# A change to a kernel

A Trainium2 kernel in Tile. Each change is traced through the code before it is run; then its result is given, and at the end why.

## The inputs

From the reference program:

~~~python
D_MODEL = 1024
BATCH = 1
SEQ = 1024
DEPTH = 1
SSD_EXPAND = 2
D_INNER = SSD_EXPAND * D_MODEL
SSD_HEAD_DIM = 64
SSD_HEADS = D_INNER // SSD_HEAD_DIM
SSD_GROUPS = 4
SSD_HEADS_PER_GROUP = SSD_HEADS // SSD_GROUPS
SSD_STATE = 128
SSD_CONV = 4
SSD_CHUNK = 128
SSD_CONV_DIM = D_INNER + 2 * SSD_GROUPS * SSD_STATE
MLA_HEADS = 16
MLA_Q_LORA = 256
MLA_KV_LORA = 128
MLA_NOPE = 64
MLA_ROPE = 32
MLA_QK_DIM = MLA_NOPE + MLA_ROPE
MLA_V_DIM = 64
MLA_WIDTH = MLA_HEADS * MLA_V_DIM
ROPE_THETA = 10000.0
ATTN_Q_BLOCK = 128
D_FF = 2816
FFN_CONV = 3
NORM_EPS = 1e-6
OFF_Z = D_INNER
OFF_XBC = OFF_Z + SSD_CONV_DIM
OFF_DT = OFF_XBC + SSD_HEADS
OFF_QA = OFF_DT + MLA_Q_LORA
OFF_KVA = OFF_QA + MLA_KV_LORA
OFF_KR = OFF_KVA + MLA_ROPE
IN_COLS = OFF_KR + 2 * D_MODEL
kernel_name = "hybrid_ssd_mla_gated_convffn"
~~~

The reference program's inputs, by name, type and shape:

~~~text
x: float32 [1, 1024, 1024]
norm_mix_g: float32 [1, 1024]
w_in: float32 [1, 1024, 7616]
conv_ssd_w: float32 [1, 4, 3072]
conv_ssd_b: float32 [1, 3072]
dt_bias: float32 [1, 32]
a_log: float32 [1, 32]
d_skip: float32 [1, 32]
ssd_norm_g: float32 [1, 2048]
w_ssd_proj: float32 [1, 2048, 1024]
q_a_norm_g: float32 [1, 256]
w_uq: float32 [1, 256, 1536]
kv_a_norm_g: float32 [1, 128]
w_ukv: float32 [1, 128, 2048]
q_norm_g: float32 [1, 96]
k_norm_g: float32 [1, 96]
w_mla_proj: float32 [1, 1024, 1024]
gate_b: float32 [1, 2048]
w_o: float32 [1, 1024, 1024]
norm_ffn_g: float32 [1, 1024]
w_up: float32 [1, 1024, 5632]
conv_ffn_w: float32 [1, 3, 5632]
conv_ffn_b: float32 [1, 5632]
w_down: float32 [1, 2816, 1024]
~~~

## The kernel

This version passes the check below. Parts that the changes do not touch are left out, as marked.

~~~python
from contextlib import ExitStack
import numpy as np
import concourse.bass as bass
import concourse.tile as tile
from concourse import mybir
from concourse._compat import with_exitstack
F32 = mybir.dt.float32
F32R = mybir.dt.float32r
I32 = mybir.dt.int32
AF = mybir.ActivationFunctionType
ALU = mybir.AluOpType
AX = mybir.AxisListType
PSUM = bass.MemoryType.PSUM
P = 128
T = 1024
NT = T // P
D = 1024
KD = D // P
EPS = 1e-6
NEG = -1.0e30
HEADS = 32
GROUPS = 4
MH = 16
FFT = 22
QSCALE = 96.0 ** -0.5
CG_MIX = 0
# ... lines 27 to 39 left out
CG_ALOG = CG_DTB + 32
CG_QR = CG_ALOG + 32
CG_KR = CG_QR + 32
NCOL = CG_KR + 32
CC_ID = 0
CC_TRI = CC_ID + 128
# ... lines 46 to 51 stand in the diff
    nc = tc.nc
    V, S, G, PE = nc.vector, nc.scalar, nc.gpsimd, nc.tensor
    const = ctx.enter_context(tc.tile_pool(name="const", bufs=1))
    dram = ctx.enter_context(tc.tile_pool(name="dram", bufs=1, space=bass.MemoryType.DRAM))
    wpool = ctx.enter_context(tc.tile_pool(name="wpool", bufs=2))
    lt = ctx.enter_context(tc.tile_pool(name="lt", bufs=3))
    hp = ctx.enter_context(tc.tile_pool(name="hp", bufs=16))
    pl = ctx.enter_context(tc.tile_pool(name="pl", bufs=2, space=PSUM))
    ac_d = dram.tile([HEADS, T], F32, name="ac_d")
    at_d = dram.tile([D, T], F32, name="at_d")
    y_d = dram.tile([2 * D, T], F32, name="y_d")
    z_d = dram.tile([2 * D, T], F32, name="z_d")
    g_d = dram.tile([2 * D, T], F32, name="g_d")
    m_d = dram.tile([D, T], F32, name="m_d")
    x2_d = dram.tile([T, D], F32, name="x2_d")
    def show(name, ap):
        if dump is not None and name in dump:
            nc.sync.dma_start(out=dump[name], in_=ap)
    cl = const.tile([P, NCOL], F32, name="cl")
    cn = const.tile([P, NCON], F32, name="cn")
    nc.scalar.dma_start(out=cn, in_=cons[:, 0:NCON])
    nc.scalar.dma_start(out=cl, in_=cols)
    ident = cn[:, CC_ID:CC_ID + 128]
    tri = cn[:, CC_TRI:CC_TRI + 128]
    ones = cn[:, CC_ONE:CC_ONE + 128]
    hgb = const.tile([P, 16], F32, name="hgb")
    hds = const.tile([P, 16], F32, name="hds")
# ... lines 79 to 85 stand in the diff
    def hs_(half):
        return slice(half * 512, half * 512 + 512)
    def rsqrt_mean(dst, ss, n):
        w = dst.shape[1]
        v = const.tile([P, 32], F32, name="rsv", bufs=1)[:, 0:w]
        a = const.tile([P, 32], F32, name="rsa", bufs=1)[:, 0:w]
        V.tensor_scalar(v, ss, 1.0 / n, EPS, op0=ALU.mult, op1=ALU.add)
        V.tensor_scalar(dst.bitcast(I32), v.bitcast(I32), 1, None, op0=ALU.logical_shift_right)
        V.tensor_scalar(dst.bitcast(I32), dst.bitcast(I32), -1.0, float(0x5F3759DF), op0=ALU.mult, op1=ALU.add)
        for _ in range(3):
            V.scalar_tensor_tensor(a, dst, -0.5, v, op0=ALU.mult, op1=ALU.mult)
            V.tensor_tensor(a, a, dst, op=ALU.mult)
            V.scalar_tensor_tensor(dst, a, 1.5, dst, op0=ALU.add, op1=ALU.mult)
    def split(raw, hi, lo):
        S.copy(hi, raw)
        V.tensor_sub(lo, raw, hi.bitcast(F32))
    def load_w(src, shape):
        raw = wpool.tile(shape, F32, name="wraw")
        nc.sync.dma_start(out=raw, in_=src)
        hi = wpool.tile(shape, F32R, name="whi")
        lo = wpool.tile(shape, F32R, name="wlo")
        split(raw, hi, lo)
        return hi, lo
    def mm3(ps, a, b, first, last):
        (ah, al), (bh, bl) = a, b
        PE.matmul(ps, lhsT=ah, rhs=bh, start=first, stop=False)
        PE.matmul(ps, lhsT=ah, rhs=bl, start=False, stop=False)
        PE.matmul(ps, lhsT=al, rhs=bh, start=False, stop=last)
    def act_tile():
        return hp.tile([P, 2, 512], F32R, name="h")
    def load_act(src, r0, s):
        raw = lt.tile([P, 512], F32, name="lt")
        nc.sync.dma_start(out=raw, in_=src[r0:r0 + P, s])
# ... lines 119 to 129 stand in the diff
            S.activation(big(), xt, AF.Square, accum_out=ss[:, i:i + 1])
        r = pool.tile([P, 4], F32, name="nr")
        rsqrt_mean(r, ss, D)
        for i, xt in enumerate(tiles):
            V.tensor_scalar(xt, xt, r[:, i:i + 1], None, op0=ALU.mult)
        res = []
        for k in range(KD):
            ps = psp.tile([P, 512], F32, name="tps")
            for i in range(4):
                PE.transpose(ps[:, i * P:(i + 1) * P], tiles[i][:, k * P:(k + 1) * P], ident)
            t = act_tile()
            S.activation(t[:, 0, :], ps, AF.Copy, scale=col(gcol + k))
            V.scalar_tensor_tensor(t[:, 1, :], ps, col(gcol + k), t[:, 0, :].bitcast(F32),
                                   op0=ALU.mult, op1=ALU.subtract)
            res.append(t)
        return res
    V.tensor_scalar(hgb, cl[:, CG_GATEB:CG_GATEB + 16], 0.5, None, op0=ALU.mult)
    V.tensor_scalar(hds, cl[:, CG_DSKIP:CG_DSKIP + 16], 0.5, None, op0=ALU.mult)
    V.tensor_scalar(qg, col(CG_QG), QSCALE, None, op0=ALU.mult)
    mctx = ctx.enter_context(ExitStack())
    mp = mctx.enter_context(tc.tile_pool(name="mp", bufs=1))
    qah = mp.tile([P, 2, T], F32R, name="qah")
    qal = mp.tile([P, 2, T], F32R, name="qal")
    kvh = mp.tile([P, T], F32R, name="kvh")
    kvl = mp.tile([P, T], F32R, name="kvl")
# ... lines 155 to 158 left out
    with tc.tile_pool(name="ap", bufs=2) as apool, tc.tile_pool(name="aps", bufs=4, space=PSUM) as aps:
        for half in range(2):
            tiles = []
            for i in range(4):
                xt = apool.tile([P, D], F32, name="xt", bufs=8)
                r0 = (half * 4 + i) * P
                (nc.sync if i % 2 else nc.scalar).dma_start(out=xt, in_=x[r0:r0 + P, :])
                tiles.append(xt)
            h.append(norm_transpose(tiles, CG_MIX, lambda: apool.tile([P, D], F32, name="junk"), apool, aps))
    def gate_tile(ct):
# ... lines 169 to 175 stand in the diff
    def z_tile(ct):
# ... lines 177 to 192 stand in the diff
        nc.scalar.dma_start(out=tabs, in_=cons[:, NCON:NCON + 256])
        cos = tabs[:, 0:128].rearrange("p (t d) -> p t d", d=16)
        sin = tabs[:, 128:256].rearrange("p (t d) -> p t d", d=16)
        rk = bp.tile([P, 4, NT, 16], F32, name="rk")
        for tab, c0 in ((rq, CG_QR), (rk, CG_KR)):
            g1 = cl[:, c0:c0 + 16].unsqueeze(1).broadcast_to([P, NT, 16])
            g2 = cl[:, c0 + 16:c0 + 32].unsqueeze(1).broadcast_to([P, NT, 16])
            G.tensor_tensor(tab[:, 0], cos, g1, op=ALU.mult)
            G.tensor_tensor(tab[:, 1], sin, g2, op=ALU.mult)
            G.tensor_tensor(tab[:, 2], sin, g1, op=ALU.mult)
            G.tensor_tensor(tab[:, 3], cos, g2, op=ALU.mult)
        ws = []
        for kp in range(4):
            raw = bp.tile([P, 2, 448], F32, name="sraw", bufs=2)
            nc.sync.dma_start(out=raw, in_=w_small[:, 2 * kp:2 * kp + 2, :])
            hi = bp.tile([P, 2, 448], F32R, name="shi", bufs=4)
            lo = bp.tile([P, 2, 448], F32R, name="slo", bufs=4)
            split(raw, hi, lo)
            ws.append((hi, lo))
        sm = bp.tile([P, NT, 448], F32, name="sm")
        for t in range(NT):
            ps = bps.tile([P, 512], F32, name="bl")
            tk = slice((t % 4) * P, (t % 4 + 1) * P)
            for k in range(KD):
                hi, lo = ws[k // 2]
                ht = h[t // 4][k]
                mm3(ps[:, :448], (ht[:, 0, tk], ht[:, 1, tk]), (hi[:, k % 2, :], lo[:, k % 2, :]), k == 0, k == KD - 1)
            S.copy(sm[:, t, :], ps[:, :448])
        show("sm", sm)
        ss = bp.tile([P, 2, NT], F32, name="lss")
        for t in range(NT):
            junk = bp.tile([P, 384], F32, name="ljunk", bufs=2)
            S.activation(junk[:, 0:256], sm[:, t, 32:288], AF.Square, accum_out=ss[:, 0, t:t + 1])
            S.activation(junk[:, 256:384], sm[:, t, 288:416], AF.Square, accum_out=ss[:, 1, t:t + 1])
        rr = bp.tile([P, 2, NT], F32, name="lrr")
        rsqrt_mean(rr[:, 0, :], ss[:, 0, :], 256)
        rsqrt_mean(rr[:, 1, :], ss[:, 1, :], 128)
        V.tensor_tensor(sm[:, :, 32:288], sm[:, :, 32:288],
                        rr[:, 0, :].unsqueeze(2).broadcast_to([P, NT, 256]), op=ALU.mult)
        V.tensor_tensor(sm[:, :, 288:416], sm[:, :, 288:416],
                        rr[:, 1, :].unsqueeze(2).broadcast_to([P, NT, 128]), op=ALU.mult)
        for b in range(3):
            for half in range(2):
                ps = bps.tile([P, 512], F32, name="tps")
                for i in range(4):
                    PE.transpose(ps[:, i * P:(i + 1) * P], sm[:, half * 4 + i, 32 + b * P:32 + (b + 1) * P], ident)
                s = hs_(half)
                dh, dl = (qah[:, b, s], qal[:, b, s]) if b < 2 else (kvh[:, s], kvl[:, s])
                g = col(CG_QA + b)
                S.activation(dh, ps, AF.Copy, scale=g)
                V.scalar_tensor_tensor(dl, ps, g, dh.bitcast(F32), op0=ALU.mult, op1=ALU.subtract)
        kr = sm[:, :, 416:448]
        sq = bp.tile([P, NT, 32], F32, name="krsq")
        V.tensor_tensor(sq, kr, kr, op=ALU.mult)
        V.tensor_reduce(krs, sq, axis=AX.X, op=ALU.add)
        tmp = bp.tile([P, NT, 16], F32, name="krtmp")
        V.tensor_tensor(krr[:, :, 0:16], kr[:, :, 0:16], rk[:, 0], op=ALU.mult)
        V.tensor_tensor(tmp, kr[:, :, 16:32], rk[:, 1], op=ALU.mult)
        V.tensor_tensor(krr[:, :, 0:16], krr[:, :, 0:16], tmp, op=ALU.subtract)
        V.tensor_tensor(krr[:, :, 16:32], kr[:, :, 0:16], rk[:, 2], op=ALU.mult)
        V.tensor_tensor(tmp, kr[:, :, 16:32], rk[:, 3], op=ALU.mult)
        V.tensor_tensor(krr[:, :, 16:32], krr[:, :, 16:32], tmp, op=ALU.add)
        v = bp.tile([P, NT, HEADS], F32, name="dv")
        e = bp.tile([P, NT, HEADS], F32, name="de")
        u = bp.tile([P, NT, HEADS], F32, name="du")
        V.tensor_tensor(v, sm[:, :, 0:32], cl[:, CG_DTB:CG_DTB + 32].unsqueeze(1).broadcast_to([P, NT, 32]),
                        op=ALU.add)
        V.tensor_scalar(e, v, -1.0, None, op0=ALU.mult)
        V.tensor_tensor(e, e, v, op=ALU.min)
        S.activation(e, e, AF.Exp)
        V.tensor_scalar(u, e, 2.0, None, op0=ALU.add)
        V.reciprocal(u, u)
        V.tensor_tensor(e, e, u, op=ALU.mult)
        V.tensor_tensor(u, e, e, op=ALU.mult)
        V.tensor_scalar(dtt, u, 1.0 / 19.0, None, op0=ALU.mult)
        for n in range(17, 1, -2):
            V.scalar_tensor_tensor(dtt, dtt, 1.0 / n, u, op0=ALU.add, op1=ALU.mult)
        V.scalar_tensor_tensor(dtt, dtt, 1.0, e, op0=ALU.add, op1=ALU.mult)
        V.tensor_scalar(v, v, 0.0, None, op0=ALU.max)
        V.scalar_tensor_tensor(dtt, dtt, 2.0, v, op0=ALU.mult, op1=ALU.add)
        show("dtt", dtt)
        ea = bp.tile([P, HEADS], F32, name="ea")
# ... lines 275 to 280 stand in the diff
        ps = bps.tile([P, 512], F32, name="tps")
        PE.matmul(ps[:, 0:256], lhsT=ones, rhs=va, start=True, stop=True)
        tot = bp.tile([P, NT * HEADS], F32, name="tot")
        S.copy(tot, ps[:, 0:256])
        S.activation(cdec.rearrange("p t h -> p (t h)"), tot, AF.Exp)
        V.tensor_tensor(tot, tot, acum.rearrange("p t h -> p (t h)"), op=ALU.subtract)
        S.activation(tot, tot, AF.Exp)
        V.tensor_scalar(dtt, dtt, 0.5, None, op0=ALU.mult)
        V.scalar_tensor_tensor(dte.rearrange("p t h -> p (t h)"), tot, 0.25, dtt.rearrange("p t h -> p (t h)"),
                               op0=ALU.mult, op1=ALU.mult)
        act_ = bp.tile([HEADS, T], F32, name="act_")
        for half in range(2):
            ps = bps.tile([P, 512], F32, name="tps")
            for i in range(4):
# ... lines 295 to 306 stand in the diff
            nc.sync.dma_start(out=wq, in_=w_uq[pr])
            nc.sync.dma_start(out=wk, in_=w_ukv[pr])
            wqh = cp.tile([P, 2, 192], F32R, name="wqh", bufs=1)
            wql = cp.tile([P, 2, 192], F32R, name="wql", bufs=1)
            wkh = cp.tile([P, 256], F32R, name="wkh", bufs=1)
            wkl = cp.tile([P, 256], F32R, name="wkl", bufs=1)
            split(wq, wqh, wql)
# ... lines 314 to 319 stand in the diff
                ps = pst.tile([P, 512], F32, name="pt")
                for k in range(2):
                    mm3(ps[:, 0:192], (qah[:, k, ts_], qal[:, k, ts_]), (wqh[:, k, :], wql[:, k, :]),
                        k == 0, k == 1)
                mm3(ps[:, 192:448], (kvh[:, ts_], kvl[:, ts_]), (wkh, wkl), True, True)
# ... lines 325 to 330 stand in the diff
                sq = sqt[:, 0:384].rearrange("p (t h d) -> p t h d", t=2, h=2)
                S.activation(sq, qk[:, t2, 0:2, :], AF.Square)
                V.tensor_reduce(ss[:, t2, 0:2], sq, axis=AX.X, op=ALU.add)
                sk = sqt[:, 384:640].rearrange("p (t h d) -> p t h d", t=2, h=2)
                S.activation(sk, qk[:, t2, 2:4, 0:64], AF.Square)
                V.tensor_reduce(ss[:, t2, 2:4], sk, axis=AX.X, op=ALU.add)
            V.tensor_tensor(ss[:, :, 2:4], ss[:, :, 2:4], krs.unsqueeze(2).broadcast_to([P, NT, 2]), op=ALU.add)
            rr = cp.tile([P, NT, 4], F32, name="qrr")
            rsqrt_mean(rr.rearrange("p t h -> p (t h)"), ss.rearrange("p t h -> p (t h)"), 96)
            for hd in range(2):
                V.tensor_tensor(qk[:, :, 2 + hd, 0:64], qk[:, :, 2 + hd, 0:64],
                                rr[:, :, 2 + hd:3 + hd].broadcast_to([P, NT, 64]), op=ALU.mult)
                V.tensor_tensor(qk[:, :, 2 + hd, 64:96], krr,
                                rr[:, :, 2 + hd:3 + hd].broadcast_to([P, NT, 32]), op=ALU.mult)
                V.tensor_tensor(qk[:, :, hd, :], qk[:, :, hd, :],
                                rr[:, :, hd:hd + 1].broadcast_to([P, NT, 96]), op=ALU.mult)
                x1 = qk[:, :, hd, 64:80]
                x2 = qk[:, :, hd, 80:96]
                ra = cp.tile([P, NT, 16], F32, name="ra", bufs=1)
                rb = cp.tile([P, NT, 16], F32, name="rb", bufs=1)
                V.tensor_tensor(ra, x1, rq[:, 2], op=ALU.mult)
                V.tensor_tensor(rb, x2, rq[:, 1], op=ALU.mult)
                V.tensor_tensor(x1, x1, rq[:, 0], op=ALU.mult)
# ... lines 354 to 379 stand in the diff
                mm3(ps[:, 0:b - a], (qT[0][:, qs], qT[1][:, qs]), (kT[0][:, a:b], kT[1][:, a:b]), True, True)
                if b == n:
                    V.tensor_tensor_reduce(ps[:, 0:b - a], ps[:, 0:b - a], negw[:, 512 - (b - a):512], 1.0, NEG * 2,
                                           ALU.add, ALU.max, nm[:, 1:2])
                else:
                    V.tensor_reduce(nm[:, 0:1], ps[:, 0:b - a], axis=AX.X, op=ALU.max, negate=True)
                pss_.append(ps)
            if len(parts) == 2:
                V.scalar_tensor_tensor(nm[:, 0:1], nm[:, 1:2], -1.0, nm[:, 0:1], op0=ALU.mult, op1=ALU.min)
            else:
                V.tensor_scalar(nm[:, 0:1], nm[:, 1:2], -1.0, None, op0=ALU.mult)
            p_ = cp.tile([P, T], F32, name="p_")
            l = cp.tile([P, 2], F32, name="l", bufs=4)
            for j, (a, b) in enumerate(parts):
                S.activation(p_[:, a:b], pss_[j][:, 0:b - a], AF.Exp, bias=nm[:, 0:1], accum_out=l[:, j:j + 1])
            if len(parts) == 2:
# ... lines 396 to 403 stand in the diff
                pT = cp.tile([P, 512], F32, name="pT", bufs=4)
                if (i + j) % 2:
                    S.copy(pT[:, 0:b - a], pt[:, 0:b - a])
                else:
# ... lines 408 to 456 stand in the diff
                S.copy(raw[:, 3 + a:3 + a + 512], ps)
                S.activation(c[:, s], ps, AF.Identity, bias=col(CG_CONVB + ct), scale=col(cw + 3))
                for k in range(3):
                    V.scalar_tensor_tensor(c[:, s], raw[:, a + k:a + k + 512], col(cw + k), c[:, s],
                                           op0=ALU.mult, op1=ALU.add)
# ... lines 462 to 469 stand in the diff
            nc.sync.dma_start(out=abc, in_=ac_d[hs, cs].partition_broadcast(P))
# ... lines 471 to 493 stand in the diff
                    hd = 2 * j + e
                    PE.matmul(yp[64 * e:64 * e + 64, j * P:(j + 1) * P], lhsT=xdt[:, hd * 64:(hd + 1) * 64],
                              rhs=seg[:, hd, :], start=True, stop=c == 0)
                if c > 0:
                    for e in range(2):
# ... lines 499 to 529 stand in the diff
                    nc.sync.dma_start(out=zt, in_=z_d[r0:r0 + P, s])
                    V.scalar_tensor_tensor(xs[j][:, s], zt, 0.5, xs[j][:, s], op0=ALU.mult, op1=ALU.mult)
                    if j == 0:
                        S.activation(sqs, xs[j][:, s], AF.Square)
                    else:
# ... lines 535 to 545 stand in the diff
                              start=True, stop=True)
                for j in range(4):
                    V.scalar_tensor_tensor(xs[j][:, s], xs[j][:, s], col(CG_SSDG + 4 * g + j), np_,
# ... lines 549 to 581 stand in the diff
        x2h = []
        for half in range(2):
            s = hs_(half)
            ya = [load_act(y_d, k * P, s) for k in range(16)]
            ms = []
            for ct in range(8):
                gt = ep.tile([P, 512], F32, name="gt")
                nc.scalar.dma_start(out=gt, in_=g_d[ct * P:(ct + 1) * P, s])
                mt = ep.tile([P, 512], F32, name="mt")
                nc.scalar.dma_start(out=mt, in_=m_d[ct * P:(ct + 1) * P, s])
                ps = pl.tile([P, 512], F32, name="lin")
                linear([load_w(w_ssd[ct, 0], [P, KD, P]), load_w(w_ssd[ct, 1], [P, KD, P])], ya, ps)
                V.scalar_tensor_tensor(gt, gt, 1.0, ps, op0=ALU.add, op1=ALU.mult)
                V.tensor_tensor(gt, gt, mt, op=ALU.add)
                m = ep.tile([P, 2, 512], F32R, name="m", bufs=8)
                S.mul(m[:, 0, :], gt, 0.5)
                V.scalar_tensor_tensor(m[:, 1, :], gt, 0.5, m[:, 0, :].bitcast(F32), op0=ALU.mult, op1=ALU.subtract)
                ms.append(m)
            x2s = []
            for i in range(4):
                t_ = ep.tile([P, D], F32, name="x2", bufs=8)
                r0 = (half * 4 + i) * P
                nc.sync.dma_start(out=t_, in_=x[r0:r0 + P, :])
                x2s.append(t_)
            x2h.append(x2s)
            for cq in range(4):
                wo = [load_w(w_o[cq, kp], [P, 4, 256]) for kp in range(2)]
                for i in range(4):
                    ps = psw.tile([P, 512], F32, name="wops")
                    tk = slice(i * P, (i + 1) * P)
# ... lines 612 to 615 left out
                    V.tensor_tensor(x2s[i][:, cq * 256:(cq + 1) * 256], ps[:, 0:256],
                                    x2s[i][:, cq * 256:(cq + 1) * 256], op=ALU.add)
            for i in range(4):
                r0 = (half * 4 + i) * P
                nc.sync.dma_start(out=x2_d[r0:r0 + P, :], in_=x2s[i])
        h2 = [norm_transpose(x2h[half], CG_FFNG, lambda: ep.tile([P, D], F32, name="junk"), ep, eps_)
              for half in range(2)]
    show("x2", x2_d)
    with tc.tile_pool(name="fp", bufs=2) as fp, tc.tile_pool(name="psd", bufs=6, space=PSUM) as psd:
        acts = []
        for j in range(FFT):
            act = fp.tile([P, T], F32, name="act", bufs=FFT)
            acts.append(act)
            for kind in range(2):
                ct = kind * FFT + j
                w = load_w(w_up[ct], [P, KD, P])
                raw = fp.tile([P, T + 2], F32, name="uraw")
                G.memset(raw[:, 0:2], 0.0)
                cw = CG_FW + 3 * ct
                for half in range(2):
                    ps = pl.tile([P, 512], F32, name="lin")
                    linear([w], h2[half], ps)
                    a = half * 512
                    S.copy(raw[:, 2 + a:2 + a + 512], ps)
                    c = act[:, a:a + 512] if kind == 0 else lt.tile([P, 512], F32, name="lt")
                    S.activation(c, ps, AF.Identity, bias=col(CG_FB + ct), scale=col(cw + 2))
                    for k in range(2):
                        V.scalar_tensor_tensor(c, raw[:, a + k:a + k + 512], col(cw + k), c, op0=ALU.mult, op1=ALU.add)
                    if kind == 0:
                        S.activation(c, c, AF.Silu)
                    else:
                        V.tensor_tensor(act[:, a:a + 512], act[:, a:a + 512], c, op=ALU.mult)
            if dump is not None and "act" in dump:
                nc.sync.dma_start(out=dump["act"][:, j, :], in_=act)
        for ch in range(2):
            banks = []
            for t in range(NT):
                if t < 6:
                    bank = psd.tile([P, 512], F32, name="dps")
                else:
                    bank = pl.tile([P, 512], F32, name="lin")
                banks.append(bank)
            ks = []
            for k in range(FFT):
                if k % 2 == 0:
                    wh, wl = load_w(w_down[ch, k // 2], [P, 2, 512])
                hi = hp.tile([P, T], F32R, name="h")
                lo = hp.tile([P, T], F32R, name="h")
                split(acts[k], hi, lo)
                for t in range(NT):
                    tk = slice(t * P, (t + 1) * P)
                    mm3(banks[t], (hi[:, tk], lo[:, tk]), (wh[:, k % 2, :], wl[:, k % 2, :]), k == 0, k == FFT - 1)
            for t in range(NT):
                xr = lt.tile([P, 512], F32, name="lt")
# ... lines 670 to 675 stand in the diff
def _cols(v):
    return v.reshape(-1, P).T
def _layout(inputs):
    a = {n: np.asarray(v) for n, v in inputs.items()}
    f = np.float32
# ... lines 681 to 684 left out
    def qk_col(g):
        return np.concatenate([g[:64], np.ones(64, f)])[:, None]
    def row(v):
        return np.broadcast_to(v[None, :], (P, v.shape[0]))
# ... lines 689 to 707 left out
    ang = np.arange(T, dtype=f)[:, None] * inv[None, :].astype(f)
    r["cons"] = np.ascontiguousarray(np.concatenate([
        np.eye(P, dtype=f),
        (i[:, None] <= i[None, :]).astype(f),
        np.ones((P, P), f),
# ... lines 713 to 724 left out
    r["w_mla"] = _tiles(a["w_mla_proj"][0])
# ... lines 726 to 729 left out
def kernel(**inputs):
# ... lines 731 to 734 left out
    for name, v in _layout(inputs).items():
        arrays[f"in_{name}"] = v
        args.append(nc.dram_tensor(f"in_{name}", v.shape, F32, kind="ExternalInput").ap())
# ... lines 738 to 742 left out
~~~

## The check

Each version is built for the chip and then run in the instruction-level simulator with its race detector on. The run must end, and the outputs must be finite and agree with the reference within bounds. A version can fail by a data race, a semaphore race, a deadlock, NaN or inf, wrong values, a read of memory that it has not written, or a refusal by the build. The simulator fills memory that was never written with NaN and refuses most reads of bytes that still belong to an earlier tile. Tile gives a tile its slot at its first write; tiles of one tag take their slots in the order in which the code first writes them, while other ready work may be reordered; a deadlock over slots is found when the kernel is built.

## Change 1, to the kernel above

~~~diff
--- before.py
+++ after.py
@@ -46,6 +46,9 @@
 CC_ONE = CC_TRI + 128
 NCON = CC_ONE + 128
 CHAIN = 4000
+FILL_S = 0.9
+FILL_T = 0.4
+FILL_D = 4.2
 @with_exitstack
 def tile_hybrid_layer(ctx: ExitStack, tc: tile.TileContext, x, cols, cons, w_main, w_small, w_uq, w_ukv,
                       w_ssd, w_mla, w_o, w_up, w_down, out, dump=None):
@@ -79,7 +82,7 @@
     qg = const.tile([P, 1], F32, name="qg")
     dtt = const.tile([P, NT, HEADS], F32, name="dtt")
     dte = const.tile([P, NT, HEADS], F32, name="dte")
-    acum = const.tile([P, NT, HEADS], F32, name="acum")
+    nacum = const.tile([P, NT, HEADS], F32, name="nacum")
     cdec = const.tile([P, NT, HEADS], F32, name="cdec")
     def col(c):
         return cl[:, c:c + 1]
@@ -119,11 +122,15 @@
         t = act_tile()
         split(raw, t[:, 0, :], t[:, 1, :])
         return t
-    def linear(ws, acts, ps):
+    def linear_steps(ws, acts, ps):
         n = len(acts)
         for k in range(n):
             hi, lo = ws[k // KD]
             mm3(ps, (hi[:, k % KD, :], lo[:, k % KD, :]), (acts[k][:, 0, :], acts[k][:, 1, :]), k == 0, k == n - 1)
+            yield 0.65
+    def linear(ws, acts, ps):
+        for _ in linear_steps(ws, acts, ps):
+            pass
     def norm_transpose(tiles, gcol, big, pool, psp):
         ss = pool.tile([P, 4], F32, name="nss")
         for i, xt in enumerate(tiles):
@@ -169,7 +176,7 @@
         w = load_w(w_main[40 + ct], [P, KD, P])
         for half in range(2):
             ps = pl.tile([P, 512], F32, name="lin")
-            linear([w], h[half], ps)
+            yield from linear_steps([w], h[half], ps)
             gt = lt.tile([P, 512], F32, name="lt")
             S.activation(gt, ps, AF.Tanh, bias=hgb[:, ct:ct + 1], scale=0.5)
             nc.sync.dma_start(out=g_d[ct * P:(ct + 1) * P, hs_(half)], in_=gt)
@@ -177,16 +184,27 @@
         w = load_w(w_main[ct], [P, KD, P])
         for half in range(2):
             ps = pl.tile([P, 512], F32, name="lin")
-            linear([w], h[half], ps)
+            yield from linear_steps([w], h[half], ps)
             zt = lt.tile([P, 512], F32, name="lt")
             S.activation(zt, ps, AF.Tanh, scale=0.5)
             V.scalar_tensor_tensor(zt, zt, 1.0, ps, op0=ALU.add, op1=ALU.mult)
             nc.sync.dma_start(out=z_d[ct * P:(ct + 1) * P, hs_(half)], in_=zt)
-    background = [(gate_tile, c) for c in range(16)] + [(z_tile, c) for c in range(16)]
-    def run_background(n):
-        for _ in range(min(n, len(background))):
-            f, c = background.pop(0)
-            f(c)
+    background = [gate_tile(c) for c in range(16)] + [z_tile(c) for c in range(16)]
+    owed = [0.0]
+    def fill(us):
+        owed[0] += us
+        while owed[0] > 0 and background:
+            t = next(background[0], None)
+            if t is None:
+                background.pop(0)
+            else:
+                owed[0] -= t
+        if not background:
+            owed[0] = 0.0
+    def drain(gens):
+        for g in gens:
+            for _ in g:
+                pass
     with tc.high_priority(offset=CHAIN), tc.tile_pool(name="bp", bufs=1) as bp, \
             tc.tile_pool(name="bps", bufs=3, space=PSUM) as bps:
         tabs = bp.tile([P, 256], F32, name="tabs")
@@ -275,6 +293,7 @@
         S.activation(ea, cl[:, CG_ALOG:CG_ALOG + 32], AF.Exp)
         V.scalar_tensor_tensor(v, dtt, -1.0, ea.unsqueeze(1).broadcast_to([P, NT, 32]), op0=ALU.mult, op1=ALU.mult)
         va = v.rearrange("p t h -> p (t h)")
+        acum = bp.tile([P, NT, HEADS], F32, name="acum")
         ps = bps.tile([P, 512], F32, name="tps")
         PE.matmul(ps[:, 0:256], lhsT=tri, rhs=va, start=True, stop=True)
         S.copy(acum.rearrange("p t h -> p (t h)"), ps[:, 0:256])
@@ -295,12 +314,13 @@
                 PE.transpose(ps[0:32, i * P:(i + 1) * P], acum[:, half * 4 + i, :], ident)
             S.copy(act_[:, hs_(half)], ps[0:32, :])
         nc.sync.dma_start(out=ac_d, in_=act_)
+        V.tensor_scalar(nacum, acum, -1.0, None, op0=ALU.mult)
         show("acum", acum)
     with tc.tile_pool(name="cp", bufs=2) as cp, tc.tile_pool(name="pss", bufs=3, space=PSUM) as pss, \
             tc.tile_pool(name="pst", bufs=2, space=PSUM) as pst, tc.tile_pool(name="psv", bufs=1, space=PSUM) as psv:
         negw = cp.tile([P, 512], F32, name="negw", bufs=1)
         nc.scalar.dma_start(out=negw, in_=cons[:, NCON + 256:NCON + 768])
-        def qkv_pair(pr):
+        def qkv_steps(pr):
             wraw = cp.tile([P, T], F32, name="p_")
             wq = wraw[:, 0:384].rearrange("p (k n) -> p k n", k=2)
             wk = wraw[:, 384:640]
@@ -314,6 +334,7 @@
             split(wk, wkh, wkl)
             qk = cp.tile([P, NT, 4, 96], F32, name="qk", bufs=1)
             vt = cp.tile([P, NT, 128], F32, name="vt")
+            qkv[pr] = (qk, vt)
             ss = cp.tile([P, NT, 4], F32, name="qss")
             for t in range(NT):
                 ts_ = slice(t * P, (t + 1) * P)
@@ -325,6 +346,7 @@
                 S.copy(qk[:, t, 0:2, :], ps[:, 0:192].rearrange("p (h d) -> p h d", d=96))
                 S.copy(qk[:, t, 2:4, 0:64], ps[:, 192:320].rearrange("p (h d) -> p h d", d=64))
                 S.copy(vt[:, t, :], ps[:, 320:448])
+                yield
             for q4 in range(4):
                 t2 = slice(q4 * 2, q4 * 2 + 2)
                 sqt = cp.tile([P, T], F32, name="p_")
@@ -354,26 +376,24 @@
                 V.tensor_tensor(x1, x1, rb, op=ALU.subtract)
                 V.tensor_tensor(x2, x2, rq[:, 3], op=ALU.mult)
                 V.tensor_tensor(x2, x2, ra, op=ALU.add)
-            return qk, vt
-        def qk_transposed(qk, hd, kind):
-            th = cp.tile([96, T], F32R, name=f"{kind}h")
-            tl = cp.tile([96, T], F32R, name=f"{kind}l")
+                yield
+        def qk_transpose(qk, hd, kind, half, th, tl):
             g = (qg if kind == "qT" else col(CG_KG))[0:96]
-            for half in range(2):
-                ps = pst.tile([P, 512], F32, name="pt")
-                for i in range(4):
-                    PE.transpose(ps[0:96, i * P:(i + 1) * P], qk[:, half * 4 + i, hd if kind == "qT" else 2 + hd, :],
-                                 ident)
-                s = hs_(half)
-                S.activation(th[:, s], ps[0:96], AF.Copy, scale=g)
-                V.scalar_tensor_tensor(tl[:, s], ps[0:96], g, th[:, s].bitcast(F32),
-                                       op0=ALU.mult, op1=ALU.subtract)
-            return th, tl
+            ps = pst.tile([P, 512], F32, name="pt")
+            for i in range(4):
+                PE.transpose(ps[0:96, i * P:(i + 1) * P], qk[:, half * 4 + i, hd if kind == "qT" else 2 + hd, :],
+                             ident)
+            s = hs_(half)
+            S.activation(th[:, s], ps[0:96], AF.Copy, scale=g)
+            V.scalar_tensor_tensor(tl[:, s], ps[0:96], g, th[:, s].bitcast(F32), op0=ALU.mult, op1=ALU.subtract)
+        def parts_of(i):
+            n = (i + 1) * P
+            return [(0, min(n, 512))] + ([(512, n)] if n > 512 else [])
         def scores(qT, kT, i):
             n = (i + 1) * P
             qs = slice(i * P, (i + 1) * P)
-            parts = [(0, min(n, 512))] + ([(512, n)] if n > 512 else [])
             nm = cp.tile([P, 2], F32, name="nm", bufs=4)
+            parts = parts_of(i)
             pss_ = []
             for j, (a, b) in enumerate(parts):
                 ps = pss.tile([P, 512], F32, name="s")
@@ -396,8 +416,10 @@
                 V.tensor_tensor(l[:, 0:1], l[:, 0:1], l[:, 1:2], op=ALU.add)
             V.reciprocal(l[:, 0:1], l[:, 0:1])
             V.tensor_scalar(p_[:, 0:n], p_[:, 0:n], l[:, 0:1], None, op0=ALU.mult)
+            return p_
+        def p_transposed(p_, i):
             res = []
-            for j, (a, b) in enumerate(parts):
+            for j, (a, b) in enumerate(parts_of(i)):
                 pt = pst.tile([P, 512], F32, name="pt")
                 for o in range(a, b, P):
                     PE.transpose(pt[:, o - a:o - a + P], p_[:, o:o + P], ident)
@@ -408,49 +430,90 @@
                     V.tensor_copy(pT[:, 0:b - a], pt[:, 0:b - a])
                 res.append(pT)
             return res
-        def attend(pr, qT, kT, vt, quad):
-            pv = psv.tile([P, 512], F32, name="pv")
-            for ii in range(4):
-                i = quad * 4 + ii
-                pT = [scores(qT[hd], kT[hd], i) for hd in range(2)]
-                for b in range(i + 1):
-                    for hd in range(2):
-                        PE.matmul(pv[hd * 64:(hd + 1) * 64, ii * P:(ii + 1) * P],
-                                  lhsT=vt[:, b, hd * 64:(hd + 1) * 64],
-                                  rhs=pT[hd][b // 4][:, (b % 4) * P:(b % 4 + 1) * P],
-                                  start=b == 0, stop=b == i)
-            ao = cp.tile([P, 512], F32, name="ao", bufs=1)
-            S.copy(ao, pv)
-            nc.sync.dma_start(out=at_d[pr * P:(pr + 1) * P, hs_(quad)], in_=ao)
         npair = MH // 2
+        qkv = [None] * (npair + 1)
+        qkvT = [None] * (npair + 1)
+        def transposed_steps(pr):
+            qk = qkv[pr][0]
+            r = {}
+            for hd in range(2):
+                for kind in ("qT", "kT"):
+                    th = cp.tile([96, T], F32R, name=f"{kind}h")
+                    tl = cp.tile([96, T], F32R, name=f"{kind}l")
+                    r[kind, hd] = (th, tl)
+            qkvT[pr] = r
+            for half in range(2):
+                for hd in range(2):
+                    for kind in ("qT", "kT"):
+                        qk_transpose(qk, hd, kind, half, *r[kind, hd])
+                        yield
+        def unit_steps(pr):
+            vt = qkv[pr][1]
+            r = qkvT[pr]
+            pend_t, pend_v, pv = [], [], None
+            pv = {}
+            for u in range(16 + 2):
+                if u < 16:
+                    i, hd = u // 2, u % 2
+                    pend_t.append((i, hd, scores(r["qT", hd], r["kT", hd], i)))
+                    fill(FILL_S)
+                if u >= 1 and pend_t and (u >= 16 or len(pend_t) > 1):
+                    i, hd, p_ = pend_t.pop(0)
+                    pend_v.append((i, hd, p_transposed(p_, i)))
+                    fill(FILL_S)
+                if len(pend_v) >= 2 and (u % 2 == 0 or u >= 16):
+                    (i, _, t0), (_, _, t1) = pend_v[:2]
+                    del pend_v[:2]
+                    if i % 4 == 0:
+                        pv[0] = psv.tile([P, 512], F32, name="pv")
+                    ii = i % 4
+                    pT = (t0, t1)
+                    for b in range(i + 1):
+                        for hd in range(2):
+                            PE.matmul(pv[0][hd * 64:(hd + 1) * 64, ii * P:(ii + 1) * P],
+                                      lhsT=vt[:, b, hd * 64:(hd + 1) * 64],
+                                      rhs=pT[hd][b // 4][:, (b % 4) * P:(b % 4 + 1) * P],
+                                      start=b == 0, stop=b == i)
+                    if ii == 3:
+                        ao = cp.tile([P, 512], F32, name="ao", bufs=1)
+                        S.copy(ao, pv[0])
+                        nc.sync.dma_start(out=at_d[pr * P:(pr + 1) * P, hs_(i // 4)], in_=ao)
+                    fill(FILL_S)
+                yield
+        def emit_qkv(pr):
+            g = qkv_steps(pr)
+            return g
         with tc.high_priority(offset=CHAIN):
-            nxt = qkv_pair(0)
-        for pr in range(npair):
-            with tc.high_priority(offset=CHAIN):
-                qk, vt = nxt
-                if pr == 0:
-                    show("qk", qk)
-                    show("vt", vt)
-                qT = [qk_transposed(qk, hd, "qT") for hd in range(2)]
-                kT = [qk_transposed(qk, hd, "kT") for hd in range(2)]
-                attend(pr, qT, kT, vt, 0)
+            drain([qkv_steps(0)])
+            if True:
+                qk, vt = qkv[0]
+                show("qk", qk)
+                show("vt", vt)
+            for _ in transposed_steps(0):
+                fill(0.5)
+            for pr in range(npair):
+                nq = qkv_steps(pr + 1) if pr + 1 < npair else iter(())
+                for u, _ in enumerate(unit_steps(pr)):
+                    next(nq, None)
+                drain([nq])
                 if pr + 1 < npair:
-                    nxt = qkv_pair(pr + 1)
-                attend(pr, qT, kT, vt, 1)
-            run_background(4)
+                    for _ in transposed_steps(pr + 1):
+                        fill(FILL_T)
     show("at", at_d)
     show("gg", g_d)
     mctx.close()
     with tc.tile_pool(name="dp", bufs=2) as dp, tc.tile_pool(name="psx", bufs=1, space=PSUM) as psx, \
             tc.tile_pool(name="psy", bufs=1, space=PSUM) as psy:
+        chan = {}
         def conv_tile(ct):
             w = load_w(w_main[16 + ct], [P, KD, P])
             raw = dp.tile([P, T + 3], F32, name="craw")
             G.memset(raw[:, 0:3], 0.0)
             c = dp.tile([P, T], F32, name="chan", bufs=12)
+            chan[ct] = c
             for half in range(2):
                 ps = pl.tile([P, 512], F32, name="lin")
-                linear([w], h[half], ps)
+                yield from linear_steps([w], h[half], ps)
                 a = half * 512
                 s = hs_(half)
                 cw = CG_CONVW + 4 * ct
@@ -462,8 +525,8 @@
                 th = lt.tile([P, 512], F32, name="lt")
                 S.activation(th, c[:, s], AF.Tanh, scale=0.5)
                 V.scalar_tensor_tensor(c[:, s], th, 1.0, c[:, s], op0=ALU.add, op1=ALU.mult)
-            return c
-        def ssd_chunk(g, c, Bt, Ct, xs, st):
+        def ssd_inputs(g, c):
+            Bt, Ct, xs = chan[16 + g], chan[20 + g], [chan[4 * g + j] for j in range(4)]
             cs = slice(c * P, (c + 1) * P)
             hs = slice(8 * g, 8 * g + 8)
             abc = dp.tile([P, 8, P], F32, name="abc")
@@ -471,23 +534,47 @@
             xp = psx.tile([P, 512], F32, name="xp")
             for j in range(4):
                 PE.transpose(xp[:, j * P:(j + 1) * P], xs[j][:, cs], ident)
+            sp = psx.tile([P, 512], F32, name="sp")
+            PE.matmul(sp[:, 0:P], lhsT=Bt[:, cs], rhs=Ct[:, cs], start=True, stop=True)
+            if c < NT - 1:
+                PE.transpose(sp[:, 256:384], Bt[:, cs], ident)
+            sm = dp.tile([P, P], F32, name="sm_")
+            V.scalar_tensor_tensor(sm, sp[:, 0:P], 0.25, tri, op0=ALU.mult, op1=ALU.mult)
+            seg = dp.tile([P, 8, P], F32, name="seg")
+            for hd in range(8):
+                S.activation(seg[:, hd, :], abc[:, hd, :], AF.Exp, bias=nacum[:, c, 8 * g + hd:8 * g + hd + 1])
+            V.scalar_tensor_tensor(seg, seg, 1.0, sm.unsqueeze(1).broadcast_to([P, 8, P]), op0=ALU.min, op1=ALU.mult)
             xv = xp.rearrange("p (h d) -> p h d", d=64)
             xdt = dp.tile([P, 512], F32, name="xdt")
             V.tensor_tensor(xdt.rearrange("p (h d) -> p h d", d=64), xv,
                             dtt[:, c, hs].unsqueeze(2).broadcast_to([P, 8, 64]), op=ALU.mult)
-            sp = psx.tile([P, 512], F32, name="sp")
-            PE.matmul(sp[:, 0:P], lhsT=Bt[:, cs], rhs=Ct[:, cs], start=True, stop=True)
-            sm = dp.tile([P, P], F32, name="sm_")
-            V.scalar_tensor_tensor(sm, sp[:, 0:P], 0.25, tri, op0=ALU.mult, op1=ALU.mult)
-            seg = dp.tile([P, 8, P], F32, name="seg")
-            for hd in range(8):
-                G.tensor_scalar(seg[:, hd, :], abc[:, hd, :], acum[:, c, 8 * g + hd:8 * g + hd + 1], 0.0,
-                                op0=ALU.subtract, op1=ALU.min)
-            S.activation(seg, seg, AF.Exp)
-            V.tensor_tensor(seg, seg, sm.unsqueeze(1).broadcast_to([P, 8, P]), op=ALU.mult)
+            xde = bt = None
+            if c < NT - 1:
+                xde = dp.tile([P, 512], F32, name="xde")
+                V.tensor_tensor(xde.rearrange("p (h d) -> p h d", d=64), xv,
+                                dte[:, c, hs].unsqueeze(2).broadcast_to([P, 8, 64]), op=ALU.mult)
+                bt = dp.tile([P, P], F32, name="bt")
+                S.copy(bt, sp[:, 256:384])
             if c > 0:
                 S.activation(abc, abc, AF.Exp)
                 V.tensor_tensor(abc, abc, Ct[:, cs].unsqueeze(1).broadcast_to([P, 8, P]), op=ALU.mult)
+            return abc, seg, xdt, xde, bt
+        def ssd_state(g, c, inp, st):
+            hs = slice(8 * g, 8 * g + 8)
+            _, _, _, xde, bt = inp
+            sn = psx.tile([P, 512], F32, name="sn")
+            PE.matmul(sn, lhsT=bt, rhs=xde, start=True, stop=True)
+            nst = dp.tile([P, 512], F32, name="st", bufs=3)
+            if c == 0:
+                S.copy(nst, sn)
+            else:
+                G.tensor_tensor(nst.rearrange("p (h d) -> p h d", d=64), st.rearrange("p (h d) -> p h d", d=64),
+                                cdec[:, c, hs].unsqueeze(2).broadcast_to([P, 8, 64]), op=ALU.mult)
+                V.tensor_tensor(nst, nst, sn, op=ALU.add)
+            return nst
+        def ssd_output(g, c, inp, st):
+            abc, seg, xdt, _, _ = inp
+            cs = slice(c * P, (c + 1) * P)
             yp = psy.tile([P, 512], F32, name="yp", bufs=2)
             for j in range(4):
                 for e in range(2):
@@ -499,31 +586,31 @@
                         hd = 2 * j + e
                         PE.matmul(yp[64 * e:64 * e + 64, j * P:(j + 1) * P], lhsT=st[:, hd * 64:(hd + 1) * 64],
                                   rhs=abc[:, hd, :], start=False, stop=True)
-            if c < NT - 1:
-                xde = dp.tile([P, 512], F32, name="xde")
-                V.tensor_tensor(xde.rearrange("p (h d) -> p h d", d=64), xv,
-                                dte[:, c, hs].unsqueeze(2).broadcast_to([P, 8, 64]), op=ALU.mult)
-                PE.transpose(sp[:, 256:384], Bt[:, cs], ident)
-                bt = dp.tile([P, P], F32, name="bt")
-                S.copy(bt, sp[:, 256:384])
-                sn = psx.tile([P, 512], F32, name="sn")
-                PE.matmul(sn, lhsT=bt, rhs=xde, start=True, stop=True)
-                nst = dp.tile([P, 512], F32, name="st")
-                if c == 0:
-                    S.copy(nst, sn)
-                else:
-                    G.tensor_tensor(nst.rearrange("p (h d) -> p h d", d=64), st.rearrange("p (h d) -> p h d", d=64),
-                                    cdec[:, c, hs].unsqueeze(2).broadcast_to([P, 8, 64]), op=ALU.mult)
-                    V.tensor_tensor(nst, nst, sn, op=ALU.add)
+            for j in range(4):
+                x_ = chan[4 * g + j]
+                V.scalar_tensor_tensor(x_[:, cs], x_[:, cs], hds[:, 4 * g + j:4 * g + j + 1],
+                                       yp[:, j * P:(j + 1) * P], op0=ALU.mult, op1=ALU.add)
+        def ssd_steps(g):
+            st = None
+            nxt = ssd_inputs(g, 0)
+            yield
+            for c in range(NT):
+                inp = nxt
+                nst = None
+                if c < NT - 1:
+                    nst = ssd_state(g, c, inp, st)
+                    nxt = ssd_inputs(g, c + 1)
+                    yield
+                ssd_output(g, c, inp, st)
                 st = nst
-            for j in range(4):
-                V.scalar_tensor_tensor(xs[j][:, cs], xs[j][:, cs], hds[:, 4 * g + j:4 * g + j + 1],
-                                       yp[:, j * P:(j + 1) * P], op0=ALU.mult, op1=ALU.add)
-            return st
-        def ssd_finish(g, xs):
+                yield
+        def ssd_finish(g):
+            xs = [chan[4 * g + j] for j in range(4)]
+            sums = []
             for half in range(2):
                 s = hs_(half)
                 sqs = dp.tile([P, 512], F32, name="sqs")
+                sums.append(sqs)
                 for j in range(4):
                     r0 = (4 * g + j) * P
                     zt = dp.tile([P, 512], F32, name="zt")
@@ -535,11 +622,16 @@
                         sq = dp.tile([P, 512], F32, name="sq_")
                         S.activation(sq, xs[j][:, s], AF.Square)
                         G.tensor_tensor(sqs, sqs, sq, op=ALU.add)
+                yield
+            for half in range(2):
+                s = hs_(half)
                 np_ = psy.tile([P, 512], F32, name="np_")
                 for i in range(4):
-                    PE.matmul(np_[:, i:i + 1], lhsT=sqs[:, i * P:(i + 1) * P], rhs=ones[:, 0:1], start=True, stop=True)
+                    PE.matmul(np_[:, i:i + 1], lhsT=sums[half][:, i * P:(i + 1) * P], rhs=ones[:, 0:1],
+                              start=True, stop=True)
                 rr = dp.tile([P, 4], F32, name="grr")
                 rsqrt_mean(rr, np_[:, 0:4], 512)
+                yield
                 np_ = psy.tile([P, 512], F32, name="np_")
                 for i in range(4):
                     PE.matmul(np_[:, i * P:(i + 1) * P], lhsT=rr[:, i:i + 1].broadcast_to([P, P]), rhs=ident,
@@ -549,33 +641,40 @@
                                            op0=ALU.mult, op1=ALU.mult)
                     r0 = (4 * g + j) * P
                     nc.sync.dma_start(out=y_d[r0:r0 + P, s], in_=xs[j][:, s])
+                yield
         def conv_group(g):
-            return conv_tile(16 + g), conv_tile(20 + g), [conv_tile(4 * g + j) for j in range(4)]
-        run_background(32)
-        nxt = conv_group(0)
+            return [conv_tile(c) for c in (16 + g, 20 + g, 4 * g, 4 * g + 1, 4 * g + 2, 4 * g + 3)]
+        def mla_tiles():
+            for half in range(2):
+                s = hs_(half)
+                at = [load_act(at_d, k * P, s) for k in range(8)]
+                for ct in range(8):
+                    w = load_w(w_mla[ct], [P, KD, P])
+                    gt = lt.tile([P, 512], F32, name="lt")
+                    nc.sync.dma_start(out=gt, in_=g_d[(8 + ct) * P:(9 + ct) * P, s])
+                    ps = pl.tile([P, 512], F32, name="lin")
+                    yield from linear_steps([w], at, ps)
+                    V.scalar_tensor_tensor(gt, gt, 1.0, ps, op0=ALU.add, op1=ALU.mult)
+                    nc.sync.dma_start(out=m_d[ct * P:(ct + 1) * P, s], in_=gt)
+        fill(1e9)
+        drain(conv_group(0))
+        fin = iter(())
         for g in range(GROUPS):
-            Bt, Ct, xs = nxt
+            background.extend(conv_group(g + 1) if g + 1 < GROUPS else [mla_tiles()])
+            if g + 2 == GROUPS:
+                pass
             with tc.high_priority(offset=CHAIN):
-                st = None
-                for c in range(NT):
-                    st = ssd_chunk(g, c, Bt, Ct, xs, st)
-                if g == 0 and dump is not None and "yr" in dump:
-                    for j in range(4):
-                        nc.sync.dma_start(out=dump["yr"][j * P:(j + 1) * P], in_=xs[j])
-                ssd_finish(g, xs)
+                for u, _ in enumerate(ssd_steps(g)):
+                    fill(FILL_D if u else 3.0)
+                    next(fin, None)
+                drain([fin])
+                fin = ssd_finish(g)
             if g + 1 < GROUPS:
-                nxt = conv_group(g + 1)
-        for half in range(2):
-            s = hs_(half)
-            at = [load_act(at_d, k * P, s) for k in range(8)]
-            for ct in range(8):
-                w = load_w(w_mla[ct], [P, KD, P])
-                gt = lt.tile([P, 512], F32, name="lt")
-                nc.sync.dma_start(out=gt, in_=g_d[(8 + ct) * P:(9 + ct) * P, s])
-                ps = pl.tile([P, 512], F32, name="lin")
-                linear([w], at, ps)
-                V.scalar_tensor_tensor(gt, gt, 1.0, ps, op0=ALU.add, op1=ALU.mult)
-                nc.sync.dma_start(out=m_d[ct * P:(ct + 1) * P, s], in_=gt)
+                fill(1e9)
+        with tc.high_priority(offset=CHAIN):
+            for _ in fin:
+                fill(4.0)
+        fill(1e9)
     show("yn", y_d)
     with tc.tile_pool(name="ep", bufs=2) as ep, tc.tile_pool(name="psw", bufs=3, space=PSUM) as psw, \
             tc.tile_pool(name="eps", bufs=3, space=PSUM) as eps_:
@@ -670,6 +769,13 @@
                 nc.scalar.dma_start(out=xr, in_=x2_d[t * P:(t + 1) * P, ch * 512:(ch + 1) * 512])
                 V.tensor_tensor(xr, banks[t], xr, op=ALU.add)
                 nc.sync.dma_start(out=out[t * P:(t + 1) * P, ch * 512:(ch + 1) * 512], in_=xr)
+    prev = None
+    for ins in nc.cur_bb.bb.instructions:
+        if ins.engine == mybir.EngineType.PE:
+            if prev is not None:
+                tc.add_manual_dep(ins, prev, mybir.DependencyInfo(mybir.DependencyClass.NoSync,
+                                                                  mybir.DependencyReason.DATA), reason="order")
+            prev = ins.name
 def _tiles(w):
     k, n = w.shape
     return np.ascontiguousarray(w.reshape(k // P, P, n // P, P).transpose(2, 1, 0, 3))
~~~

### Trace

1. The hunks in order.
- Constants `FILL_*`.
- The const tile `acum` becomes `nacum`.
- `linear` becomes the generator `linear_steps`; `gate_tile` and `z_tile` yield; `fill` steps them (tags `lin`, `lt`, `whi`, `wlo`).
- `acum` moves to pool `bp`; `nacum = -acum` is written by VectorE.
- `qkv_steps`, `qk_transpose`, `p_transposed`, `transposed_steps`, `unit_steps` replace `attend` (tags `p_`, `pT`, `pt`, `s`, `pv`, `qk`, `vt`, `qTh`/`qTl`/`kTh`/`kTl`).
- `conv_tile` yields and records `chan[ct]` (12 slots).
- `ssd_chunk` is split into inputs, state and output; `seg` is computed differently; `st` gets 3 slots.
- `ssd_finish` yields; `mla_tiles` becomes background work (tag `h`, 16 slots).
- A final loop chains TensorE instructions with `add_manual_dep`.

2. `nacum` and `acum`. `acum` is read in `bp` only (`tot`, the transposes, the negation). `nacum` is written before phase D reads it. Nothing reads unwritten bytes here.

3. The new `seg`. Before: `min(abc - acum, 0)` and then `Exp`. Now: `S.activation(seg[:, hd, :], abc[:, hd, :], AF.Exp, bias=nacum[...])`, then `min(seg, 1.0) * sm`. Entry [p, f] is `exp(acum[f] - acum[p])`. `acum` is the `tri` cumulative sum of `v = -dtt*ea`, which is negative, so for f < p the argument is positive: up to 127 terms of `dt*exp(A_log)`. fp32 `exp` overflows above about 88.7, which needs a mean `dt*ea` of only 0.7 over a chunk in one of 32 heads. The line `op0=ALU.min` with 1.0 brings inf back to 1 before the multiply by the masked zero, so no NaN follows. The inf still stands in the `seg` tile between the two instructions. `setup_inputs` is left out, so the magnitude is not shown. With larger decay rates among 32 heads, an overflow in that tile is likely.

4. `sp`: the transpose into columns 256:384 now directly follows the `start=True` matmul into 0:128. Neither accumulates; only bits are cleared (the Trainium skill, PSUM — Partial Sum Buffer), so both results stay. Tile orders the VectorE and ScalarE reads of the bank.

5. Attention pipeline by hand. u=0: scores(0,0). u=1: scores(0,1), transpose (0,0). u=2: scores(1,0), transpose (0,1), PV i=0. u=15: scores(7,1), transpose (7,0). u=16: transpose (7,1), PV 7, `ao`. u=17 is empty. All eight PV blocks are emitted. `pT` has 4 slots: at i≥4 two heads times two parts make 4 live, PV i is emitted at u=2i+2 before the next transposes at u=2i+3. In `pv`, each head's block begins with `start=b == 0` on its own two quadrants and runs to its end before the next block on them starts.

6. Tag `p_`, 2 slots, shared by scores, `wraw` and `sqt`. At step u, scores(u) is written while scores(u-1) is live; its readers, the transposes, follow in the same step. After the yield only scores(u) is live and `next(nq)` takes the other slot for `wraw` or `sqt`. Their readers (`split`, `tensor_reduce`) are emitted at once and do not need the transposes of scores(u). The four `sqt` tiles, emitted on the ninth `next`, rotate through whichever slot frees; if allocation alternates strictly, the second `sqt` would need the slot of scores(8), whose transposes come at u=9 behind the scores(9) matmuls. Those need only an `s` bank, freed by an `Exp` that needs a `p_` slot after all four `sqt`. At u=9, i=4: two parts each. Scores(8) holds banks until its `Exp`, which has run; scores(9) matmuls then get banks without scores(9)'s `Exp`, the transposes follow, and the slot frees. No cycle either way.

7. `qk` (1 slot): `qk(pr+1)` is first written after `transposed_steps(pr)`, its last reader, is emitted. `vt` has 2 slots for pr and pr+1. The q/k transposed tiles of pr+1 take both slots of each tag after `unit_steps(pr)` has emitted all scores. `pt` tiles are evacuated directly. A half-finished background `lin` group uses its own bank; `start` stays on k=0.

8. `z_d` and `g_d`: `fill(1e9)` empties the background before `drain(conv_group(0))`, so every write is emitted before its reader. `owed` resets at `if not background`.

9. `chan`, 12 slots. Group 0 holds 6, group 1 the other 6 during `ssd_steps(0)`. During `ssd_steps(1)` group 2 needs group 0's slots. B0 and C0 are free; the four x tiles wait for `ssd_finish(0)`, still pending in `fin`. `ssd_steps` yields 16 times; `ssd_finish` has 6 yields, so `next(fin)` at u=0..5 emits all. Fill so far: 3.0 + 5×4.2 = 24 by u=5. One conv tile costs 16×0.65 = 10.4. Tiles 1 and 2 take 20.8 and use the B0 and C0 slots. At u=5 the third tile has about 5 steps of half 0; its first write to `c` comes after step 8, at u=6. By then the last `y_d` store of group 0 is emitted (u=5). The forced TensorE order has the `np_` matmuls ahead of anything that waits, so this closes, narrowly.

10. SSD tags. `ssd_inputs(c+1)` is emitted before `ssd_output(c)`: `abc`, `seg`, `xdt` have 2 live in 2 slots. `xde`, `bt` are consumed by `ssd_state`. `st` needs old and new in 3 slots. `ssd_output(c)` overwrites columns `cs` of chunk c, already read by `xp(c)`; chunk c+1 is other columns. `sums` holds 2 in 2 slots. PSUM: `xp`, `sp`, `sn`, 2 `yp`, `np_`, 2 `lin` = 8 banks, unchanged.

11. `mla_tiles` needs `h` slots: all 16 are held until conv group 3 ends, which `fill(1e9)` after g=2 emits in full before g=3. `gt` holds one of 3 `lt` slots across yields, and no other `lt` user is emitted then. Extra SBUF is one `st` slot, 2 KiB.

12. The final loop. `add_manual_dep(ins, prev, ...)` with `prev = ins.name` matches the way `issue_after` puts an edge from a later instruction to an earlier one: program order on TensorE, which steps 5 to 11 found free of cycles. The loop runs after the pools close; how the builder treats `nc.cur_bb.bb.instructions` there is not shown, and the Trainium skill does not say.

13. Weighing. No race, stale read or slot cycle follows from the printed lines; step 9 is the tightest and closes on the step count. The one new hazard is the unclamped `Exp` of step 3, which can put inf into `seg` on the way in phase D on any schedule. The `min` keeps outputs finite, so a pass remains if the inputs stay small or intermediate inf is tolerated. The failure classes count inf on the way, and a sum over 127 positions probably passes 88.7, so the forecast is inf in `seg`, with a pass second and a build problem third.

Verdict before the run: it produces NaN or inf (chance of passing: 36 in 100).

### Result

The version produced NaN or inf.

~~~text
NonfiniteError: dt.float32@abc_8915_set:[[1024, 128], [1, 128]]_acted has 5676 nonfinite elements, 34.6435546875%
~~~

## Trying a fix

Step 3 found this. `abc_8915` with 128 elements at row step 1024 is `abc[:, hd, :]`, input of the biased `Exp`; 5676 of 16384 results are nonfinite. `min` with 1.0 follows too late. The exponent needs its clamp at 0 before `Exp`.

~~~diff
--- before.py
+++ after.py
@@ -543,5 +543,7 @@
             seg = dp.tile([P, 8, P], F32, name="seg")
             for hd in range(8):
-                S.activation(seg[:, hd, :], abc[:, hd, :], AF.Exp, bias=nacum[:, c, 8 * g + hd:8 * g + hd + 1])
+                V.tensor_scalar(seg[:, hd, :], abc[:, hd, :], nacum[:, c, 8 * g + hd:8 * g + hd + 1], 0.0,
+                                op0=ALU.add, op1=ALU.min)
+            S.activation(seg, seg, AF.Exp)
             V.scalar_tensor_tensor(seg, seg, 1.0, sm.unsqueeze(1).broadcast_to([P, 8, P]), op0=ALU.min, op1=ALU.mult)
             xv = xp.rearrange("p (h d) -> p h d", d=64)
~~~

Every exponent is now at most 0, so `Exp` stays within 1 and the later `min` changes nothing that matters. The sum with `nacum` equals the old subtraction of `acum`. No tile or slot is added, and `abc` is still read before its own in-place `Exp`. The extra VectorE work shifts the schedule. The remaining risk is a fault later in phase D or beyond that this stop hid, which weighs less than the direct cure. Chance of passing: 84 in 100.

The patched version passed the check.

The run confirms that with the clamp ahead of `Exp` phase D and all later phases pass in the simulator; the patched version was not run on a chip. The patch cures the overflow. It gives up the bias fused into ScalarE's `Exp` and adds eight VectorE instructions per chunk; GpSimd, which clamped here before the change, could take them. The later `min` with 1.0 is now redundant.

## Why change 1 failed

The rule comes from the message: the simulator stops at a non-finite activation result, before `op0=ALU.min` is reached. The earlier kernel was protected by `op1=ALU.min` with 0.0 ahead of `Exp`.

By the code, the `min` with 1.0 would clamp inf before the multiply by `sm`, so likely only the checker objects; chip not run.

The trace in hindsight. Step 3 decided it. It rested on a guess, because `setup_inputs` is left out; the message confirms the overflow and settles that inf in an intermediate activation result is refused.

Step 6's clause that the `s` bank is freed by an `Exp` after all four `sqt` is wrong: scores(9) takes two banks, freed by the `Exp` calls of earlier scores, which precede the `sqt` tiles, as the end of the step says. Step 11's extra SBUF leaves out the 1 KiB per partition that `acum` adds to pool `bp`. Step 12's "after the pools close" holds for the phase pools only; those entered on `ctx`, such as `const` and `pl`, are still open at the loop. None of these slips touches the verdict.

Step 12 rested on unshown builder behaviour. The patched version keeps that loop, the `p_` and `chan` rotations, and `mla_tiles`, so those doubts close with its build.

To carry over. When a change moves a clamp from before `Exp` to after it, bound the argument over the masked entries too: above about 88.7 the activation result is inf, and the simulator stops there even though a later `min` would remove it.
